# A change to a kernel

A Trainium2 kernel in raw Bass. Each change is traced through the code before it is run; then its result is given, and at the end why.

## The inputs

From the reference program:

~~~python
D_MODEL = 1024
BATCH = 1
SEQ = 512
DEPTH = 1
NORM_EPS = 1e-6
NEG_INF = -1e30
TOP_BONUS = 1e9
NUM_BUCKETS = 32
T5_MAX_DISTANCE = 128
NSA_HEADS = 8
NSA_KV_GROUPS = 2
NSA_HEAD_DIM = 64
CMP_LEN = 32
CMP_STRIDE = 16
SEL_BLOCK = 64
SEL_TOPK = 16
WINDOW = 512
NSA_Q_BLOCK = 128
NSA_WIDTH = NSA_HEADS * NSA_HEAD_DIM
NSA_KV_WIDTH = NSA_KV_GROUPS * NSA_HEAD_DIM
N_NSA_BRANCH = 3
GLA_HEADS = 4
GLA_KEY_DIM = 64
GLA_VAL_DIM = 128
GLA_GATE_RANK = 16
GLA_GATE_TAU = 16.0
GLA_CHUNK = 64
MOBA_HEADS = 8
MOBA_HEAD_DIM = 64
MOBA_BLOCK = 256
MOBA_TOPK = 3
MOBA_Q_BLOCK = 32
MOBA_WIDTH = MOBA_HEADS * MOBA_HEAD_DIM
N_BRANCHES = 3
FFN_HIDDEN = ((8 * D_MODEL + 3 * 256 - 1) // (3 * 256)) * 256
D_IN = sum(SPLIT_SIZES)
kernel_name = 'hybrid_nsa_gla_moba_block'
_drawn_inputs = setup_inputs
def setup_inputs(seed: int = 0) -> dict:
    key = jax.random.key(seed)
    ks = jax.random.split(key, 22)
    L, dk = DEPTH, NSA_HEAD_DIM
    def nrm(k, shape, scale):
        return jax.random.normal(k, shape, jnp.float32) * scale
    return {
        'x': nrm(ks[0], (BATCH, SEQ, D_MODEL), 1.0),
        'rel_bias': nrm(ks[1], (NUM_BUCKETS, NSA_HEADS + MOBA_HEADS), 0.2),
        'norm_mix_pre': 1.0 + nrm(ks[2], (L, D_MODEL), 0.02),
        'norm_mix_post': 1.0 + nrm(ks[3], (L, D_MODEL), 0.02),
        'norm_ffn_pre': 1.0 + nrm(ks[4], (L, D_MODEL), 0.02),
        'norm_ffn_post': 1.0 + nrm(ks[5], (L, D_MODEL), 0.02),
        'w_in': nrm(ks[6], (L, D_MODEL, D_IN), D_MODEL ** -0.5),
        'nsa_pe_k': nrm(ks[7], (L, CMP_LEN, dk), 0.1),
        'nsa_pe_v': nrm(ks[8], (L, CMP_LEN, dk), 0.1),
        'nsa_cmp_k_w1': nrm(ks[9], (L, CMP_LEN * dk, dk), (CMP_LEN * dk) ** -0.5),
        'nsa_cmp_k_w2': nrm(ks[10], (L, dk, dk), dk ** -0.5),
        'nsa_cmp_v_w1': nrm(ks[11], (L, CMP_LEN * dk, dk), (CMP_LEN * dk) ** -0.5),
        'nsa_cmp_v_w2': nrm(ks[12], (L, dk, dk), dk ** -0.5),
        'gla_gate_w2': nrm(ks[13], (L, GLA_GATE_RANK, GLA_HEADS * GLA_KEY_DIM), GLA_GATE_RANK ** -0.5),
        'gla_gate_b': nrm(ks[14], (L, GLA_HEADS * GLA_KEY_DIM), 0.1),
        'gla_norm': 1.0 + nrm(ks[15], (L, GLA_VAL_DIM), 0.02),
        'w_branch_a': nrm(ks[16], (L, NSA_WIDTH, D_MODEL), NSA_WIDTH ** -0.5),
        'w_branch_b': nrm(ks[17], (L, GLA_HEADS * GLA_VAL_DIM, D_MODEL), (GLA_HEADS * GLA_VAL_DIM) ** -0.5),
        'w_branch_c': nrm(ks[18], (L, MOBA_WIDTH, D_MODEL), MOBA_WIDTH ** -0.5),
        'w_out': nrm(ks[19], (L, D_MODEL, D_MODEL), D_MODEL ** -0.5),
        'w_ffn_in': nrm(ks[20], (L, D_MODEL, 2 * FFN_HIDDEN), D_MODEL ** -0.5),
        'w_ffn_out': nrm(ks[21], (L, FFN_HIDDEN, D_MODEL), FFN_HIDDEN ** -0.5),
    }
def setup_inputs(seed=0):
    import zlib
    import numpy as np
    out = dict(_drawn_inputs(seed))
    spreads = {}
    factors = {'norm_mix_post': 3.635,
     'norm_ffn_pre': 3.462,
     'norm_ffn_post': 16.234,
     'nsa_pe_k': 34.768,
     'gla_norm': 3.809,
     'rel_bias': 2.716,
     'nsa_pe_v': 4.48}
    for name, (base, spread) in spreads.items():
        noise = np.random.default_rng([zlib.crc32(name.encode()), seed]).standard_normal(out[name].shape)
        drawn = base * np.exp(spread * noise) if base else spread * noise
        out[name] = jnp.asarray(drawn.astype(out[name].dtype))
    for name, factor in factors.items():
        out[name] = (out[name] * factor).astype(out[name].dtype)
    return out
~~~

## The kernel

This version passes the check below. Parts that the changes do not touch are left out, as marked.

~~~python
from contextlib import ExitStack
import numpy as np
import concourse.bass as bass
from concourse import mybir
F32 = mybir.dt.float32
F32R = mybir.dt.float32r
BF16 = mybir.dt.bfloat16
U16 = mybir.dt.uint16
U8 = mybir.dt.uint8
ALU = mybir.AluOpType
ACT = mybir.ActivationFunctionType
AX = mybir.AxisListType
P = 128
SEQ, D = 512, 1024
NT = SEQ // P
KD = D // P
HID = 2816
NF = HID // P
EPS = 1e-6
# ... lines 20 to 52 left out
Z_ORDER = [(0, 1), (1, 1), (0, 0), (1, 0), (2, 1), (3, 1), (2, 0), (3, 0)]
# ... lines 54 to 64 left out
FIRST_MOBA = STRAIGHT.index(("cq", 0))
# ... lines 66 to 81 left out
def single_bank_chunks():
    index = {}
    for c, (kind, j) in enumerate(STRAIGHT):
        if kind not in ("bv", "br", "nx", "cv"):
            index[c] = len(index)
    return index
# ... lines 88 to 91 left out
C_O = STRAIGHT.index(("kc", 0))
# ... lines 93 to 107 left out
def operand(p, name):
    return len(OPERANDS) * p + OPERANDS.index(name)
# ... lines 110 to 122 left out
def program(nc, wpack, small_d, rows_d, mask_d, x_d, xt_d, pre_d, out_d):
    ctx = ExitStack()
    with ctx:
        def sem(name):
            return ctx.enter_context(nc.semaphore(name))
        bank = [ctx.enter_context(nc.psum_tensor(f"bank{i}", [P, 512], F32)) for i in range(8)]
# ... lines 129 to 143 left out
        stat = at(69.5, "stat", [P, 96])
        minus_half = at(69.875, "minus_half", [P, 4])
        gsq = at(70, "gsq", [P, 512])
        headones = stat[:, 80:82]
# ... lines 148 to 163 left out
        xs = at(0, "xs", [P, NT, D])
        rb = at(16, "rb", [P, NT, P])
        junk_act = at(20, "junk_act", [P, D])
        junk_dve = at(24, "junk_dve", [P, D])
# ... lines 168 to 212 left out
        xr = at(88, "xr", [P, NT, D])
        wpost = at(104, "wpost", [P, D])
        wfpre = at(108, "wfpre", [P, D])
        x1 = at(128, "x1", [P, NT, D])
        xn = at(144, "xn", [P, 2, D])
        junk = at(152, "junk", [P, 512])
        junk_x = at(154, "junk_x", [P, D])
# ... lines 220 to 232 left out
        dn_shape = {"w": [P, 2, DOWN_PAIRS, D], "s": [P, DOWN_PAIRS, 256], "t": [P, DOWN_PAIRS, 512]}
# ... lines 234 to 244 left out
        zn = at(176, "zn", [P, 2, D])
        wfpost = at(184, "wfpost", [P, D])
        junk_z = at(24, "junk_z", [P, 512])
# ... lines 248 to 308 left out
        norm_weighted = sem("norm_weighted")
        y_full, norm_sq, norm_ms, norm_rstd, x1_ready = (sem("y_full"), sem("norm_sq"), sem("norm_ms"), sem("norm_rstd"),
# ... lines 311 to 321 left out
        dn_hi, dn_lo, dn_done, saved_out, joined_out = (sem("dn_hi"), sem("dn_lo"), sem("dn_done"), sem("saved_out"),
                                                        sem("joined_out"))
        block = ctx.enter_context(nc.Block())
        def landed(eng, slot, turn):
            eng.wait_ge(w_in[slot], 16 * (turn + 1))
        def lo_split(eng, c):
            if c < N_EARLY:
                eng.wait_ge(w_lo_dve, c + 1)
            elif c < C_MERGE:
                eng.wait_ge(w_lo_pool, c + 1 - N_EARLY)
            else:
                eng.wait_ge(w_lo_dve, count(c) + 1 - C_POOL)
        def raw_free(eng, c):
            if C_SEVEN <= c < C_FOUT:
                eng.wait_ge(op_lo, len(OPERANDS) * ((c - C_SEVEN) // 2 + 1))
            else:
                eng.wait_ge(w_hi, count(c) + 1)
                lo_split(eng, c)
        def operand_slot(eng, o):
            if o >= RING:
                eng.wait_ge(op_used, used_at(o - RING))
            else:
                eng.wait_ge(w_used, C_FIN + 4 if o < 6 else C_SEVEN)
        def operand_raw(p, name):
            c = C_SEVEN + 2 * p + (name[1] == "2")
            cols = slice(512 * (name[2] == "2"), 512 * (name[2] == "2") + 512)
            return raw[:, c % RAW_SLOTS, cols], c
        def operand_in(eng, c):
            landed(eng, c % RAW_SLOTS, c // RAW_SLOTS)
        def seven_bank(p, i):
            return bank[3 * (p % 2) + i][:, 0:256]
        def width_of(c):
            return NX_W * len(NX_K[c]) if c < len(NX_K) else CHUNK
        def split_weights(c):
            return extra.get(c) or (wh[:, c % SPLIT_SLOTS, :], wl[:, c % SPLIT_SLOTS, :])
        def slot_free(eng, c):
            if c < N_FIRST:
                return
            if c in (C_OUT + 4, C_OUT + 5, C_FIN, C_FIN + 1):
                eng.wait_ge(pv_done, len(UNITS))
            elif c in (C_FIN + 2, C_FIN + 3):
                eng.wait_ge(d_ml, KD)
            elif c in (C_OUT + 6, C_OUT + 7):
                eng.wait_ge(w_used, c - 3)
            elif c in (C_FIN + 4, C_FIN + 5):
                eng.wait_ge(w_used, C_OUT + 8)
            elif c in (C_FOUT, C_FOUT + 1):
                eng.wait_ge(op_used, used_at(operand(N_PAIRS - 2, "a22")))
            else:
                eng.wait_ge(w_used, count(c) - SPLIT_SLOTS + 1)
        def split_act(k):
            return ash[k % 2][:, :], asl[k % 2][:, :]
        def summed(eng, name, g):
            eng.wait_ge(part_sum, 4 + DOWN_SUMS.index((name, g)) + 1)
        def down_left(name, g, low=False):
            if name in ("s1", "s2", "s4"):
                return (dn_low if low else dn)[name, g][:, :, :]
            pairs = (act_low if low else act)[:, F_DOWN + 2 * DOWN_PAIRS * g:F_DOWN + 2 * DOWN_PAIRS * (g + 1), :]
            row, col = {"a11": (0, 0), "a12": (0, 1), "a21": (1, 0), "s3": (1, 0), "a22": (1, 1)}[name]
            return pairs.rearrange("p (j k) n -> p j k n", k=2)[:, :, col, 256 * row:256 * row + 256]
        def down_right(name, g, low=False):
            if name in ("t1", "t2", "t4"):
                return (dn_low if low else dn)[name, g][:, :, :]
            row, col = {"b11": (0, 0), "b12": (0, 1), "t3": (0, 1), "b21": (1, 0), "b22": (1, 1)}[name]
# ... lines 386 to 391 stand in the diff
            if t < NT - 1:
                eng.wait_ge(tm_done, 3 * group + t + 1)
            else:
                eng.wait_ge(w_used, c + 1)
        def y_part_done(eng, t, half):
            if 2 * t + half < 2 * NT - 1:
                eng.wait_ge(y_full, 2 * t + half + 1)
            else:
                eng.wait_ge(w_used, C_OUT + 8)
        def aux_full(eng, name):
            eng.wait_ge(aux_done, AUX_AT[name] + 1)
        def aux_out(eng, name):
            eng.wait_ge(aux_free[AUX_AT[name] % 2], AUX_AT[name] // 2 + 1)
        def aux_bank(name):
            return bank[6 + AUX_AT[name] % 2]
        def kx_part(kx, ps, kv, odd, g):
            return (kx[64 * odd:64 * odd + 64, kv, :, 32 * g:32 * g + 32],
                    ps[64 * g:64 * g + 64, :].rearrange("p (n l o) -> p l n o", l=8, o=2)[:, :, :, odd])
        def pe_cols(kv):
            at_ = (S_PEK, S_PEV)[kv]
            return small[:, at_:at_ + 32].rearrange("p (l c) -> p l c", c=4)
        def rstd(t):
            return stat[:, 4 + t:5 + t]
        def single_bank(c):
            return bank[4 + (SINGLE[c] + 1) % 2]
        def slot_of(kind, j=0):
            return STRAIGHT.index((kind, j))
        def head_column(n):
            return 4 * (n % 2) + n // 2 if n < 8 else n
        def query(n):
            return aqs[:, n, :] if n < 8 else cqs[:, n - 8, :]
        def keys(br, n):
            if br == "m":
                return cks[:, n - 8, :], ckx[:, n % 2, :]
            kv = 2 * (br == "w") + n % 2
            return ak[:, kv, 0, :], ak[:, kv, 1, :]
        def values(br, n, j):
            return cv[:, j, n - 8, :] if br == "m" else av[:, j, 2 * (br == "w") + n % 2, :]
        def probs(u):
            i = UNITS[u][2]
            return sc[:, u // 4 % 3, P_AT[i]:P_AT[i] + P * (i + 1)]
        def stat_of(u, k):
            i = UNITS[u][2]
            return ast[:, u // 4 % 3, k, i:i + 1]
        def far_bias(eng, n):
            h = head_column(n)
            eng.tensor_copy(fullb[:, n % 2, 0:256], small[:, S_FAR + h:S_FAR + h + 1].broadcast_to([P, 256])).then_inc(bias_far, 1)
        def score_bank(u):
            return bank[u % 2]
        def gate_bank(f):
            return bank[6 + f % 2]
# ... lines 443 to 465 left out
        def attention_act(sa, hi):
            sa.wait_ge(near_out, 32)
            for u in range(STEPS):
                if u < len(UNITS):
                    sa.wait_ge(s_max, u + 1)
                    sa.activation(probs(u), probs(u), ACT.Exp, bias=stat_of(u, 0), scale=-1.0,
# ... lines 472 to 508 left out
        def compressed_scores(ve, link):
            aux_out(ve, "cbias")
            by_head = cmpb[:, :, :].rearrange("p q (a r) -> p (q a) r", a=2)
            for t in range(NT):
# ... lines 513 to 515 left out
                link(ve.tensor_tensor(mine, both[:, :, 0, :], by_head[:, :, 24 - 8 * t:56 - 8 * t], ALU.add))
                ve.tensor_tensor(mine, mine, both[:, :, 1, :], ALU.add).then_inc(tm_free[t], 1)
            for t in range(NT):
                ve.wait_ge(tm_free[t], 5)
            link(ve.tensor_reduce(cst[:, 0, :], pcs[:, :, :], AX.X, ALU.max))
            link(ve.tensor_scalar(cst[:, 0, :], cst[:, 0, :], -1e29, None, ALU.max))
            ve.tensor_tensor(pcs[:, :, :], pcs[:, :, :], cst[:, 0, :].unsqueeze(2).broadcast_to([P, 32, 32]),
                             ALU.subtract).then_inc(cs_sub, 1)
        def compressed_probs(ve, link):
            ve.wait_ge(cs_exp, 1)
            link(ve.tensor_reduce(cst[:, 1, :], pcs[:, :, :], AX.X, ALU.add))
            link(ve.tensor_scalar(cst[:, 1, :], cst[:, 1, :], 1e-20, None, ALU.max))
            link(ve.reciprocal(cst[:, 2, :], cst[:, 1, :]))
            ve.wait_ge(gate_ready, 1)
            link(ve.tensor_tensor(cst[:, 3, :].rearrange("p (t h) -> p t h", t=NT),
                                  cst[:, 2, :].rearrange("p (t h) -> p t h", t=NT),
                                  gate[:, :, :].rearrange("p t (h b) -> p t h b", b=3)[:, :, :, 0], ALU.mult))
            ve.wait_ge(ob_out, 32)
            for g in range(2):
                for copy in range(2):
                    at_ = 64 * g + 32 * copy
                    ve.tensor_tensor(pcs2[:, :, :, at_:at_ + 32],
                                     pcs[:, :, :].rearrange("p (t g q) n -> p q t g n", t=NT, g=2)[:, :, :, g, :],
                                     cst[:, 3, :].rearrange("p (t g q) -> p q t g", t=NT, g=2)[:, :, :, g:g + 1]
                                     .broadcast_to([P, 4, NT, 32]), ALU.mult).then_inc(cs_prob, 1)
# ... lines 541 to 546 left out
        def attention_dve(ve, link, lo, stacked_low):
            ve.wait_ge(ob_out, 32)
            ve.wait_ge(near_out, 32)
            for u in range(STEPS):
                if u < len(UNITS):
# ... lines 552 to 559 left out
                    ve.tensor_tensor_reduce(probs(u), score_bank(u)[:, 0:n], fullb[:, k % 2, 512 - n:512],
                                            -1.0, 3e38, ALU.add, ALU.min, stat_of(u, 0)).then_inc(s_max, 1)
# ... lines 562 to 569 left out
                if u % 4 == 0 and 0 <= H < len(PASSES):
# ... lines 571 to 577 left out
                    else:
                        g = 3 * head_column(n) + (1 if br == "s" else 2)
                        link(ve.reciprocal(mine[:, 3, :], mine[:, 1, :]))
                        ve.tensor_tensor(mine[:, 2, :], mine[:, 3, :], gate[:, :, g], ALU.mult).then_inc(s_rcp, 1)
# ... lines 582 to 588 left out
                if n is not None:
                    part = head_rows(n)[0]
                    ve.wait_ge(head_part, n + 1)
                    ve.tensor_tensor(part, output_bank(n)[0:64, :], part, ALU.add).then_inc(head_sum, 1)
# ... lines 593 to 706 left out
        def _(sp):
# ... lines 708 to 827 left out
            for m in range(2):
                product_done(sp, 1, m)
            sp.dma_start(wfpost[:, :], rows_d[2, :, :]).then_inc(posts_in, 16)
            for t in range(NT):
                cols = slice(0, D) if t < NT - 1 else slice(0, 512)
# ... lines 833 to 836 left out
        def _(pool):
# ... lines 838 to 853 left out
            for t in range(NT):
                pool.wait_ge(ms_ready, t + 1)
                pool.tensor_tensor(stat[:, 4 + t:5 + t], stat[:, t:t + 1], minus_half[:, 0:1], ALU.pow).then_inc(rstd_ready, 1)
# ... lines 857 to 863 left out
            def scale(u):
                n = P * (UNITS[u][2] + 1)
                pool.wait_ge(s_rcp, u // 4 + 1)
                pool.tensor_tensor(probs(u), probs(u), stat_of(u, 2).broadcast_to([P, n]), ALU.mult).then_inc(s_prob, 1)
# ... lines 868 to 871 left out
            for c in range(C_MERGE):
# ... lines 873 to 878 left out
                if 0 <= k < NT:
                    pool.wait_ge(o_ms, k + 1)
                    pool.tensor_tensor(stat[:, 32 + 4 * k:36 + 4 * k], stat[:, 16 + 4 * k:20 + 4 * k],
                                       minus_half[:, 0:4], ALU.pow).then_inc(o_rstd, 1)
            for u in range(len(UNITS) + 8):
                if u < len(UNITS):
                    scale(u)
# ... lines 886 to 890 left out
            def y_power(t):
                pool.wait_ge(norm_ms, t + 1)
                pool.tensor_tensor(stat[:, 8 + t:9 + t], stat[:, 4 + t:5 + t], minus_half[:, 0:1],
                                   ALU.pow).then_inc(norm_rstd, 1)
            def x_power(t):
                pool.wait_ge(x_ms, t + 1)
                pool.tensor_tensor(stat[:, 24 + t:25 + t], stat[:, 20 + t:21 + t], minus_half[:, 0:1],
# ... lines 898 to 901 left out
            for t in range(NT):
                pool.wait_ge(norm_ms, NT + t + 1)
                pool.tensor_tensor(stat[:, 40 + t:41 + t], stat[:, 36 + t:37 + t], minus_half[:, 0:1],
                                   ALU.pow).then_inc(norm_rstd, 1)
        @block.scalar
        def _(sa):
            sa.dma_start(pre[:, :], pre_d[:, :]).then_inc(pre_in, 16)
            sa.wait_ge(zeros_ready, 3)
            sa.activation(stat[:, 90:91], minus_half[:, 0:1], ACT.Copy)
# ... lines 911 to 917 left out
            def input_hi(k):
                sa.wait_ge(xT_in[XT_PART[k]], 16 * XT_PART.count(XT_PART[k]))
                sa.activation(xwh[:, k, :], xT[:, k, :], ACT.Copy, scale=pre[:, k:k + 1]).then_inc(xw_hi, 1)
            def x_squares_in(t):
# ... lines 922 to 924 left out
                sa.activation(junk_act[:, :], xs[:, t, :], ACT.Square, accum_out=stat[:, 12 + t:13 + t]).then_inc(sq_act, 1)
# ... lines 926 to 947 left out
            for c in range(len(NX_K) - 1, C_MERGE):
                kind, j = STRAIGHT[c]
                if kind == "nx":
                    sa.wait_ge(rstd_ready, NT)
                    for t in range(NT):
                        tile_done(sa, c, 0, t)
                        sa.activation(agx[:, t, :], bank[t][:, 2 * P:NX_W], ACT.Copy, scale=rstd(t)).then_inc(agx_ready, 1)
# ... lines 955 to 971 left out
                elif kind in ("ks", "kw", "aq", "cq", "ck"):
                    first, second, factor = stacked(kind, j)
                    for hi_, _, of in (first, second):
                        sa.activation(hi_, of(ps), ACT.Copy, scale=factor).then_inc(s_hi, 1)
# ... lines 976 to 983 left out
                elif kind == "nx":
                    for t in range(NT):
                        sa.activation(av[:, t, :, 0:64], bank[t][:, 0:256].rearrange("p (h d) -> p h d", d=64),
                                      ACT.Copy, scale=rstd(t)).then_inc(v_hi, 1)
# ... lines 988 to 992 left out
                if c == 3:
# ... lines 994 to 997 left out
                    sa.activation(zz[:, 0, :], zz[:, 0, :], ACT.Exp, scale=-1.0).then_inc(softplus, 1)
                    sa.wait_ge(softplus, 2)
                    sa.activation(gate[:, :, :], agx[:, :, 16:40], ACT.Exp, scale=-1.0).then_inc(gate_exp, 1)
# ... lines 1001 to 1027 left out
                if C_O <= c < C_O + NT:
# ... lines 1029 to 1032 left out
                    sa.activation(gsq[:, :], bank[t][:, :], ACT.Square).then_inc(o_sq, 1)
# ... lines 1034 to 1042 left out
                if c == C_O + 4:
                    for t in range(NT):
                        sa.wait_ge(ot_full, t + 1)
                        sa.activation(obh[:, :, P * t:P * t + P], bank[t][:, :].rearrange("p (h c) -> p h c", h=4),
                                      ACT.Copy, scale=small[:, S_GNORM:S_GNORM + 1]).then_inc(ot_hi, 1)
                    sa.wait_ge(hid_step, 1)
                    sa.activation(ghid[:, 3, :], ghid[:, 2, :], ACT.Exp, scale=-1.0).then_inc(hid_step, 1)
# ... lines 1050 to 1081 left out
            def y_squares(t, half):
                y_part_done(sa, t, half)
                if 2 * t + half > 0:
                    sa.wait_ge(norm_sq, 2 * t + half)
                sa.activation(junk[:, :], bank[4 * (1 - half) + t][:, :], ACT.Square,
                              accum_out=stat[:, 48 + 2 * t + half:49 + 2 * t + half]).then_inc(norm_sq, 1)
            def x_squares(t):
# ... lines 1089 to 1091 left out
                sa.activation(junk_x[:, :], x1[:, t, :], ACT.Square,
                              accum_out=stat[:, 28 + t:29 + t]).then_inc(x_sq, 1)
# ... lines 1094 to 1123 left out
            def operand_hi(p, name):
# ... lines 1125 to 1131 left out
                else:
                    source = ops[o % RING][:, :]
                    sa.wait_ge(op_sum, 4 * p + ("s1", "s2", "s4", "s3").index(name) + 1)
# ... lines 1135 to 1169 left out
                    hi(C_FOUT)
                    hi(C_FOUT + 1)
                operand_hi(p + 1, "s1")
                operand_hi(p + 1, "a12")
                part_copy(p, 2)
                operand_hi(p + 1, "s2")
                operand_hi(p + 1, "s4")
                operand_hi(p + 1, "s3")
                part_copy(p, 3)
                if p % 2 == 0:
                    sa.wait_ge(y_out, p + 1)
                    sa.activation(gated[:, 0, :], gated[:, 0, :], ACT.Silu).then_inc(g_sig, 1)
                operand_hi(p + 1, "a22")
                if p % 2 == 0:
                    sa.wait_ge(c22_out, p + 1)
                    sa.activation(gated[:, 1, 256:512], gated[:, 1, 256:512], ACT.Silu).then_inc(g_sig, 1)
            act_hi(1)
            for k in range(2, F_DOWN):
                act_hi(k)
                hi(C_FOUT + k)
            def down_high(o):
                i, g = divmod(o, 2)
                left, right = DOWN[i]
                if left[0] == "s":
                    summed(sa, left, g)
                else:
                    sa.wait_ge(f_free, NF + 2)
                if o < 4:
                    lo_split(sa, C_DOWN - 4 + o)
                else:
                    sa.wait_ge(dn_done, operand_done(o - 4))
                sa.activation(dnh_left[o % 4][:, :, :], down_left(left, g), ACT.Copy)
                if right[0] == "t":
                    summed(sa, right, g)
                else:
                    sa.wait_ge(load_in[g], 48)
                if o < 2:
                    sa.wait_ge(a_lo, 6 + 3 * o)
                elif o < 4:
                    sa.wait_ge(w_used, count(C_DOWN - 1) + 1)
                sa.activation(dnh_right[o % 4][:, :, :], down_right(right, g), ACT.Copy).then_inc(dn_hi, 1)
            def keep(i, b):
                sa.wait_ge(dn_done, i + 1)
                if i < 2:
                    sa.wait_ge(w_used, count(C_DOWN - 2) + 1)
                sa.activation(kept[i][:, :], bank[b][:, :], ACT.Copy).then_inc(saved_out, 1)
            def copy_out(i, m, b):
                product_done(sa, i, m)
                if i == 5:
                    sa.wait_ge(joined_out, m + 1)
# ... lines 1220 to 1231 stand in the diff
            for i, b in enumerate((2, 3, 4, 5)):
                keep(i, b)
            down_high(2)
            down_high(3)
            down_high(4)
            copy_out(0, 0, 2)
            copy_out(0, 1, 3)
            down_high(5)
            down_high(6)
            copy_out(1, 0, 4)
            copy_out(1, 1, 5)
            for o in range(7, 12):
                down_high(o)
            z_square(0, 1)
            z_square(1, 1)
            down_high(12)
            z_square(0, 0)
            z_square(1, 0)
            down_high(13)
            copy_out(5, 0, 2)
            copy_out(5, 1, 3)
            z_square(2, 1)
            z_square(3, 1)
            z_square(2, 0)
            z_square(3, 0)
            sa.wait_ge(out_ready, NT + 1)
            sa.dma_start(out_d[0, (NT - 1) * P:NT * P, 512:1024], x1[:, NT - 1, 512:1024]).then_inc(stored, 16)
        @block.vector
        def _(ve):
            chain = [0]
            def link(ins):
                chain[0] += 1
                ins.then_inc(dchain, 1)
                ve.wait_ge(dchain, chain[0])
            def x_sum(t):
                ve.wait_ge(load_in[t], 16)
                link(ve.tensor_tensor_reduce(junk_dve[:, :], xs[:, t, :], xs[:, t, :], 1.0, 0.0, ALU.mult, ALU.add,
                                             stat[:, 12 + t:13 + t]))
            def x_average(t):
                if t:
                    ve.wait_ge(sq_act, t)
                ve.tensor_scalar(stat[:, t:t + 1], stat[:, 12 + t:13 + t], 1.0 / D, EPS, ALU.mult,
                                 ALU.add).then_inc(ms_ready, 1)
            def input_lo(k):
                ve.wait_ge(xw_hi, k + 1)
                ve.scalar_tensor_tensor(out=xwl[:, k, :], in0=xT[:, k, :], scalar=pre[:, k:k + 1],
                                        in1=xwh[:, k, :].bitcast(F32), op0=ALU.mult,
                                        op1=ALU.subtract).then_inc(xw_lo, 1)
            def normal(k):
                ve.scalar_tensor_tensor(out=xT[:, k, :], in0=xT[:, k, :], scalar=pre[:, k:k + 1], in1=rrow[:, :],
                                        op0=ALU.mult, op1=ALU.mult).then_inc(hn_ready, 1)
# ... lines 1283 to 1291 left out
            link(ve.memset(gsq[:, 0:P], 0.0))
# ... lines 1293 to 1310 left out
            ve.tensor_copy(rb[:, :, :], stat[:, 4:8].unsqueeze(2).broadcast_to([P, NT, P])).then_inc(rb_ready, 1)
# ... lines 1312 to 1339 left out
            def gla_mul(l):
# ... lines 1341 to 1348 left out
                ve.tensor_tensor(z[:, :, 0, :], z[:, :, 0, :], level_view(gk[:, :], s)[:, :, 0, :],
                                 ALU.mult).then_inc(z_ready, 1)
                for odd in range(2):
                    rows = slice(64 * odd, 64 * odd + 64)
                    later = "p (g n u s) -> p g n u s"
                    ve.tensor_tensor(qblock[rows, l % 2, :, odd, :].rearrange("p g (n s) -> p g n s", s=s),
                                     zz[rows, l % 2, :].rearrange(later, g=8, u=2, s=s)[:, :, :, 1, :],
                                     gq[rows, :].rearrange(later, g=8, u=2, s=s)[:, :, :, 1, :],
                                     ALU.mult).then_inc(z_ready, 1)
# ... lines 1358 to 1379 left out
            def stacked_low(c):
# ... lines 1381 to 1383 left out
                for half, (hi_, lo_, of) in enumerate((first, second)):
                    ve.wait_ge(s_hi, 8 + 2 * order.index((kind, j)) + half + 1)
                    ins = ve.scalar_tensor_tensor(out=lo_, in0=of(single_bank(c)), scalar=factor,
                                                  in1=hi_.bitcast(F32), op0=ALU.mult, op1=ALU.subtract)
                ins.then_inc(s_free[SINGLE[c] % 2], 1)
            def hidden_rows(c):
# ... lines 1390 to 1392 left out
                link(ve.tensor_copy(ghid[:, 1 + kv, 0:66], ps[0:64, 66:132]))
                link(ve.tensor_tensor(ghid[:, 4 + kv, 0:66], ps[0:64, 0:66], ghid[:, 1 + kv, 0:66], ALU.add))
                ve.tensor_scalar(ghid[:, 0, 64 * kv:64 * kv + 64], ghid[:, 4 + kv, 0:64],
                                 ghid[:, 4 + kv, 64:65], None, ALU.add).then_inc(s_free[SINGLE[c] % 2], 1)
            for c in range(C_MERGE):
# ... lines 1398 to 1400 left out
                if c == 9:
                    ve.wait_ge(gate_exp, 1)
                    g2 = gate[:, :, :].rearrange("p t g -> p (t g)")
                    link(ve.tensor_scalar(g2, g2, 1.0, None, ALU.add))
# ... lines 1405 to 1411 left out
                if kind == "bq":
                    ve.wait_ge(w_used, c + 1)
                    ve.scalar_tensor_tensor(out=gq[:, 512 * j:512 * j + 512], in0=ps[:, :], scalar=0.125,
                                            in1=rrow[:, :], op0=ALU.mult, op1=ALU.mult).then_inc(done, 1)
                elif kind == "bk":
                    ve.wait_ge(w_used, c + 1)
                    ve.tensor_tensor(gk[:, 512 * j:512 * j + 512], ps[:, :], rrow[:, :], ALU.mult).then_inc(done, 1)
                elif kind in ("kc", "vc"):
# ... lines 1420 to 1422 left out
                    for odd, g in KX_PARTS:
                        dst, src = kx_part(kxl, ps, kv, odd, g)
                        ins = ve.tensor_tensor(dst, src, kx_part(kxh, ps, kv, odd, g)[0].bitcast(F32), ALU.subtract)
# ... lines 1426 to 1428 left out
                elif kind == "nx" and j == 2:
                    for t in range(NT):
                        ve.wait_ge(v_hi, t + 1)
                        ve.scalar_tensor_tensor(out=av[:, t, :, 64:128],
                                                in0=bank[t][:, 0:256].rearrange("p (h d) -> p h d", d=64),
                                                scalar=rstd(t), in1=av[:, t, :, 0:64].bitcast(F32), op0=ALU.mult,
# ... lines 1435 to 1441 left out
                if c == 3:
                    for k in range(2):
                        aux_full(ve, f"z{k}")
                        ve.tensor_tensor(gz[:, 512 * k:512 * k + 512].rearrange("p (t n) -> p t n", t=2),
                                         aux_bank(f"z{k}")[:, :].rearrange("p (t n) -> p t n", t=2),
                                         small[:, S_GB:S_GB + 256].unsqueeze(1).broadcast_to([P, 2, 256]),
                                         ALU.add).then_inc(aux_free[AUX_AT[f"z{k}"] % 2], 1)
# ... lines 1449 to 1484 left out
                if c == 9:
                    ve.wait_ge(kd_sub, 4)
                    ve.tensor_tensor(kd[:, :], kd[:, :], gk[:, :], ALU.mult).then_inc(kd_ready, 1)
                if c == 10:
                    ve.tensor_tensor(qb[:, :], qb[:, :], gq[:, :], ALU.mult).then_inc(kd_ready, 1)
                if c == 13:
                    ve.tensor_tensor(zz[:, 1, :], gq[:, :], gk[:, :], ALU.mult).then_inc(qk_ready, 1)
                    gla_pick(6)
                    for odd in range(2):
                        link(ve.memset(headones[:, odd:odd + 1], 0.0))
# ... lines 1495 to 1501 left out
                if 12 <= c < 15:
# ... lines 1503 to 1506 left out
                    for p in range(2):
                        for odd in range(2):
# ... lines 1509 to 1511 left out
                            else:
                                ins = ve.scalar_tensor_tensor(out=state[rows, t, p, cols], in0=state[rows, t - 1, p, cols],
                                                              scalar=ebl[rows, 4 * p + t:4 * p + t + 1],
                                                              in1=ps_s[rows, p, cols], op0=ALU.mult, op1=ALU.add)
                            ins.then_inc(st_out, 1)
                    ve.wait_ge(st_out, 4 * t + 4)
                if C_O <= c < C_O + NT:
                    t = c - C_O
                    ve.wait_ge(o_sq, t + 1)
                    link(ve.tensor_reduce(stat[:, 64 + 4 * t:68 + 4 * t],
                                          gsq[:, :].rearrange("p (h c) -> p h c", h=4), AX.X, ALU.add))
                    ve.tensor_scalar(stat[:, 16 + 4 * t:20 + 4 * t], stat[:, 64 + 4 * t:68 + 4 * t], 1.0 / 128, EPS,
                                     ALU.mult, ALU.add).then_inc(o_ms, 1)
# ... lines 1525 to 1529 left out
                    for h in range(4):
                        ins = ve.scalar_tensor_tensor(out=gr[:, t, P * h:P * h + P], in0=ps_o[:, P * h:P * h + P],
                                                      scalar=stat[:, 32 + 4 * t + h:33 + 4 * t + h],
                                                      in1=gr[:, t, P * h:P * h + P], op0=ALU.mult, op1=ALU.mult)
                    ins.then_inc(o_out, 1)
                if c == C_O + 4:
                    for t in range(NT):
                        ve.wait_ge(ot_hi, t + 1)
                        ve.scalar_tensor_tensor(out=obl[:, :, P * t:P * t + P],
                                                in0=bank[t][:, :].rearrange("p (h c) -> p h c", h=4),
                                                scalar=small[:, S_GNORM:S_GNORM + 1],
                                                in1=obh[:, :, P * t:P * t + P].bitcast(F32), op0=ALU.mult,
# ... lines 1542 to 1544 left out
                    link(ve.tensor_tensor(ghid[:, 1, :], ghid[:, 0, :], ghid[:, 0, :], ALU.mult))
                    link(ve.tensor_scalar(ghid[:, 1, :], ghid[:, 1, :], GELU_3, GELU_1, ALU.mult, ALU.add))
                    link(ve.tensor_tensor(ghid[:, 2, :], ghid[:, 1, :], ghid[:, 0, :], ALU.mult))
                    ve.tensor_scalar(ghid[:, 2, :], ghid[:, 2, :], -80.0, None, ALU.max).then_inc(hid_step, 1)
                    ve.wait_ge(hid_step, 2)
                    link(ve.tensor_scalar(ghid[:, 3, :], ghid[:, 3, :], 1.0, None, ALU.add))
                    link(ve.reciprocal(ghid[:, 3, :], ghid[:, 3, :]))
                    ve.tensor_tensor(ghid[:, 5, :], ghid[:, 3, :], ghid[:, 0, :], ALU.mult).then_inc(hid_step, 1)
                if c == C_O + 6:
                    aux_full(ve, "cmp")
                    ps_c = aux_bank("cmp")
                    link(ve.tensor_copy(ckc[0:64, 0, :], ps_c[0:64, 0:64]))
# ... lines 1557 to 1560 left out
                    for g in range(2):
                        for copy in range(2):
                            rows = slice(64 * g + 32 * copy, 64 * g + 32 * copy + 32)
                            values_c = ps_c[32 * g:32 * g + 32, 64:128]
                            link(ve.tensor_copy(cvv[g][rows, 0:64], values_c))
# ... lines 1566 to 1570 left out
                if c == FIRST_MOBA:
                    compressed_scores(ve, link)
                if c == FIRST_MOBA + 1:
                    compressed_probs(ve, link)
# ... lines 1575 to 1583 left out
            attention_dve(ve, link, lo, stacked_low)
            for s in range(N_GATES):
# ... lines 1586 to 1598 left out
                ve.tensor_tensor(m if b == 0 else prod[:, :], sig[:, s % 2, :], bank[PRODUCT_BANKS[s % 6]][:, :],
                                 ALU.mult).then_inc(d_free, 1)
                if b > 0:
                    ve.wait_ge(d_free, s + 1)
                    ve.tensor_tensor(m, m, prod[:, :], ALU.add).then_inc(d_acc, 1)
# ... lines 1604 to 1608 left out
            def y_mean(t):
                ve.wait_ge(norm_sq, 2 * t + 2)
                link(ve.tensor_tensor(stat[:, t:t + 1], stat[:, 48 + 2 * t:49 + 2 * t],
                                      stat[:, 49 + 2 * t:50 + 2 * t], ALU.add))
                ve.tensor_scalar(stat[:, 4 + t:5 + t], stat[:, t:t + 1], 1.0 / D, EPS, ALU.mult,
                                 ALU.add).then_inc(norm_ms, 1)
            ve.wait_ge(xr_in, 16 * NT)
            ve.wait_ge(posts_in, 32)
            def weighted(t, half):
                ve.wait_ge(norm_sq, 2 * t + half + 1)
                cols = slice(512 * half, 512 * half + 512)
                ve.tensor_tensor(x1[:, t, cols], bank[4 * (1 - half) + t][:, :], wpost[:, cols], ALU.mult).then_inc(norm_weighted, 1)
            def residual(t):
                ve.wait_ge(norm_rstd, t + 1)
                ve.wait_ge(norm_weighted, 2 * t + 2)
                ve.scalar_tensor_tensor(out=x1[:, t, :], in0=x1[:, t, :], scalar=stat[:, 8 + t:9 + t],
                                        in1=xr[:, t, :], op0=ALU.mult, op1=ALU.add).then_inc(x1_ready, 1)
            def x_mean(t):
                ve.wait_ge(x_sq, t + 1)
                ve.tensor_scalar(stat[:, 20 + t:21 + t], stat[:, 28 + t:29 + t], 1.0 / D, EPS, ALU.mult,
                                 ALU.add).then_inc(x_ms, 1)
            def normalised(t):
                ve.wait_ge(x_rstd, t + 1)
                ve.wait_ge(x1_ready, t + 1)
                ve.scalar_tensor_tensor(out=xn[:, t % 2, :], in0=x1[:, t, :], scalar=stat[:, 24 + t:25 + t],
                                        in1=wfpre[:, :], op0=ALU.mult, op1=ALU.mult).then_inc(n_ready, 1)
# ... lines 1635 to 1653 left out
            def plain(f):
# ... lines 1655 to 1657 left out
                ve.tensor_tensor(act[:, f, :], silu[:, f % 2, :], up[:, :], ALU.mult).then_inc(f_free, 1)
            def whole(i, k, tokens):
                rows, cols = slice(4 * k, 4 * k + 4), slice(256 * tokens, 256 * tokens + 256)
                link(ve.tensor_tensor(halves[i][:, :, :], hh[:, rows, cols].bitcast(F32),
                                      hl[:, rows, cols].bitcast(F32), ALU.add))
# ... lines 1663 to 1669 left out
            def operand_sum(p, name):
# ... lines 1671 to 1676 left out
                if name == "s1":
                    for n in ("a11", "a21"):
                        operand_in(ve, a[n][1])
                    ins = ve.tensor_tensor(out, a["a21"][0], a["a22"][0], ALU.add)
                elif name == "s2":
                    ve.wait_ge(op_sum, 4 * p + 1)
                    ins = ve.tensor_tensor(out, ops[operand(p, "s1") % RING][:, :], a["a11"][0], ALU.subtract)
                elif name == "s4":
                    ve.wait_ge(op_sum, 4 * p + 2)
                    ins = ve.tensor_tensor(out, a["a12"][0], ops[operand(p, "s2") % RING][:, :], ALU.subtract)
                else:
                    ins = ve.tensor_tensor(out, a["a11"][0], a["a21"][0], ALU.subtract)
# ... lines 1689 to 1697 left out
            def joined(p, i):
                out = gated if p % 2 == 0 else upper
                if i == 0:
# ... lines 1701 to 1703 left out
                    ve.tensor_tensor(to, seven_bank(p, 2), part[:, p % 2, 0, :], ALU.add).then_inc(z_out_, 1)
                elif i == 1:
# ... lines 1706 to 1708 left out
                    ve.tensor_tensor(to, seven_bank(p, 1), part[:, p % 2, 2, :], ALU.add).then_inc(y_out, 1)
                else:
                    ve.wait_ge(part_out, 4 * p + 4)
                    to = gated[:, 1, 256:512] if p % 2 == 0 else upper[:, 2, :]
                    ve.tensor_tensor(to, part[:, p % 2, 3, :], part[:, p % 2, 1, :], ALU.add).then_inc(c22_out, 1)
            def first_act(p):
# ... lines 1715 to 1718 left out
                ve.tensor_tensor(act[:, f, :], gated[:, 0, :], upper[:, 0:2, :].rearrange("p a n -> p (a n)"),
                                 ALU.mult).then_inc(f_free, 1)
            def second_act(p):
# ... lines 1722 to 1724 left out
                ve.tensor_tensor(act[:, f, 256:512], gated[:, 1, 256:512], upper[:, 2, :], ALU.mult)
            def last_act(p):
# ... lines 1727 to 1729 left out
                ve.tensor_tensor(act[:, f, 0:256], gated[:, 1, 0:256], seven_bank(p, 0), ALU.mult).then_inc(x_out[1], 1)
# ... lines 1731 to 1797 left out
            def down_sum(name, g):
# ... lines 1799 to 1805 left out
                if name == "s1":
                    ins = ve.tensor_tensor(a["s1"], a["a21"], a["a22"], ALU.add)
                elif name == "s2":
                    summed(ve, "s1", g)
                    ins = ve.tensor_tensor(a["s2"], a["s1"], a["a11"], ALU.subtract)
                elif name == "s3":
                    ins = ve.tensor_tensor(a["a21"], a["a11"], a["a21"], ALU.subtract)
                elif name == "s4":
                    summed(ve, "s2", g)
                    ins = ve.tensor_tensor(a["s4"], a["a12"], a["s2"], ALU.subtract)
                elif name == "t1":
                    ins = ve.tensor_tensor(b["t1"], b["b12"], b["b11"], ALU.subtract)
                elif name == "t3":
                    ins = ve.tensor_tensor(b["b12"], b["b22"], b["b12"], ALU.subtract)
                elif name == "t2":
                    summed(ve, "t1", g)
                    ins = ve.tensor_tensor(b["t2"], b["b22"], b["t1"], ALU.subtract)
                else:
                    summed(ve, "t2", g)
                    ins = ve.tensor_tensor(b["t4"], b["b21"], b["t2"], ALU.subtract)
# ... lines 1826 to 1828 left out
                left, right = DOWN[i]
                ve.wait_ge(dn_hi, o + 1)
                ve.wait_ge(part_sum, 4 + len(DOWN_SUMS))
                ve.tensor_tensor(down_left(left, g, True), down_left(left, g), dnh_left[o % 4][:, :, :].bitcast(F32),
                                 ALU.subtract)
                ve.tensor_tensor(down_right(right, g, True), down_right(right, g),
                                 dnh_right[o % 4][:, :, :].bitcast(F32), ALU.subtract).then_inc(dn_lo, 1)
            def first_into_c11(m):
                ve.wait_ge(saved_out, 4 + m + 1)
                ve.tensor_tensor(bank[m][:, :], bank[m][:, :], copied[m][:, :], ALU.add).then_inc(joined_out, 1)
            def fifth_into_c22(m):
                ve.wait_ge(saved_out, 4 + 3 + m)
                ve.tensor_tensor(bank[6 + m][:, :], bank[6 + m][:, :], copied[2 + m][:, :], ALU.add).then_inc(joined_out, 1)
            def sixth_into_c12(m):
                ve.wait_ge(saved_out, 3 + m)
                product_done(ve, 2, m)
                ve.tensor_tensor(kept[2 + m][:, :], bank[2 + m][:, :], kept[2 + m][:, :], ALU.add).then_inc(joined_out, 1)
            def c12(m):
                product_done(ve, 3, m)
                ve.wait_ge(joined_out, 5 + m)
                ve.tensor_tensor(bank[4 + m][:, :], bank[4 + m][:, :], kept[2 + m][:, :], ALU.add).then_inc(joined_out, 1)
            def plain_into_c21(m):
                ve.wait_ge(saved_out, 4 + 5 + m)
                ve.tensor_tensor(bank[2 + m][:, :], bank[2 + m][:, :], kept[m][:, :], ALU.add).then_inc(joined_out, 1)
            def c22(m):
                ve.wait_ge(joined_out, 3 + m)
                ve.tensor_tensor(bank[6 + m][:, :], bank[6 + m][:, :], copied[m][:, :], ALU.add).then_inc(joined_out, 1)
            between = {2: DOWN_SUMS[0:2], 3: DOWN_SUMS[2:5], 4: DOWN_SUMS[5:8], 5: DOWN_SUMS[8:10], 6: DOWN_SUMS[10:12],
                       7: DOWN_SUMS[12:14], 8: DOWN_SUMS[14:16]}
            for k in range(2, F_DOWN):
                act_lo(k)
                lo(C_FOUT + k)
                for name, g in between.get(k, ()):
                    down_sum(name, g)
            for o in range(5):
                down_low(o)
            first_into_c11(0)
            first_into_c11(1)
            down_low(5)
            down_low(6)
            fifth_into_c22(0)
            fifth_into_c22(1)
            down_low(7)
            down_low(8)
            sixth_into_c12(0)
            sixth_into_c12(1)
            down_low(9)
            down_low(10)
            c12(0)
            c12(1)
# ... lines 1879 to 1890 stand in the diff
                ve.wait_ge(norm_rstd, NT + t + 1)
                ve.wait_ge(norm_weighted, 2 * NT + (3, 4, 7, 8)[t])
                ve.scalar_tensor_tensor(out=x1[:, t, cols], in0=zn[:, t % 2, cols], scalar=stat[:, 40 + t:41 + t],
                                        in1=x1[:, t, cols], op0=ALU.mult, op1=ALU.add).then_inc(out_ready, 1)
            ve.wait_ge(posts_in, 48)
            z_weight(0, 1)
            z_weight(1, 1)
            down_low(12)
            z_weight(0, 0)
            z_mean(0)
            z_weight(1, 0)
# ... lines 1902 to 1909 stand in the diff
            ve.wait_ge(out_ready, 2)
            z_weight(2, 1)
            z_weight(3, 1)
            z_weight(2, 0)
            z_mean(2)
            z_out(2, slice(0, D))
            z_weight(3, 0)
            z_mean(3)
            z_out(3, slice(0, 512))
            z_out(3, slice(512, D))
        @block.tensor
        def _(te):
            mm = nc.tensor.matmul
            def three(out, lh, ll, rh, rl, start, stop):
                mm(out, ll, rh, start=start, stop=False, skip_group_check=True)
                mm(out, lh, rl, start=False, stop=False, skip_group_check=True)
                return mm(out, lh, rh, start=False, stop=stop, skip_group_check=True)
            def feature_major(out, c, ks=range(KD), x=(hh, hl)):
                high, low = split_weights(c)
                for k in ks:
                    cols = slice(k * P, k * P + P)
                    last = three(out, high[:, cols], low[:, cols], x[0][:, k, :], x[1][:, k, :], k == 0, k == KD - 1)
                return last
            def first_products(k, parts, t):
                j, i = NX_OF[k]
                high, low = split_weights(j)
                cols = slice(i * NX_W, i * NX_W + NX_W)
                for part in parts:
                    x, weights = {"both": (xwh, high), "x_lo": (xwl, high), "w_lo": (xwh, low)}[part]
                    last = mm(bank[t][:, 0:NX_W], x[:, k, t * P:t * P + P], weights[:, cols],
                              start=part == "both" and k == 0, stop=part == "w_lo" and k == KD - 1,
                              skip_group_check=True)
                return last
            te.wait_ge(dchain, 1)
            for _ in range(WARM):
                mm(bank[7][:, 0:P], gsq[:, 0:P], gsq[:, 0:P], start=True, stop=True)
            te.wait_ge(const_ready, 1)
            for k in range(KD):
                j, i = NX_OF[k]
                if i == 0:
                    te.wait_ge(w_hi, j + 1)
                te.wait_ge(xw_hi, k + 1)
                if k < KD - 1:
                    for t in range(NT):
                        first_products(k, ("both",), t)
                    te.wait_ge(xw_lo, k + 1)
                    for t in range(NT):
                        first_products(k, ("x_lo",), t)
                    if i == 0:
                        lo_split(te, j)
                    for t in range(NT):
                        first_products(k, ("w_lo",), t)
                else:
                    te.wait_ge(xw_lo, KD)
                    for t in range(NT):
                        last = first_products(k, ("both", "x_lo", "w_lo"), t)
                        if t < NT - 1:
                            last.then_inc(tm_done, 1)
            last.then_inc(w_used, 3)
            def aux_free_for(name):
                n = AUX_AT[name]
# ... lines 1971 to 2294 left out
            def down_block(i, g, m):
# ... lines 2296 to 2301 left out
                if g == 0:
# ... lines 2303 to 2306 left out
                    else:
                        te.wait_ge(joined_out, (1, 5, 9)[i - 4] + m)
# ... lines 2309 to 2324 left out
def pack_weights(a):
# ... lines 2326 to 2349 left out
    for n in range(KD):
        for b in range(3):
            out.append(tiles(w[:, M_G + D * b + P * n:M_G + D * b + P * n + P]))
# ... lines 2353 to 2360 left out
    for q, half in OUT_ORDER:
# ... lines 2362 to 2387 left out
def kernel(**inputs):
# ... lines 2389 to 2391 left out
    rows = np.stack([np.broadcast_to(a[n][0], (P, D)) for n in
# ... lines 2393 to 2401 left out
    args.append(nc.dram_tensor("x_out", (1, SEQ, D), F32, kind="ExternalOutput").ap())
    program(nc, *args)
    return run_bass_kernel_spmd(nc, [arrays], core_ids=[0]).results[0]["x_out"]
~~~

## The check

Each version is built for the chip and then run in the instruction-level simulator with its race detector on. The run must end, and the outputs must be finite and agree with the reference within bounds. A version can fail by a data race, a semaphore race, a deadlock, NaN or inf, wrong values, a read of memory that it has not written, or a refusal by the build. The simulator fills memory that was never written with NaN and refuses most reads of bytes that still belong to an earlier tile.

## Change 1, to the kernel above

~~~diff
--- before.py
+++ after.py
@@ -386,6 +386,11 @@
             return (dn_low if low else dn)["sw", g][:, row, :, 512 * col:512 * col + 512]
         def product_done(eng, i, m):
             eng.wait_ge(dn_done, N_PLAIN + block_of(i, 1, m) + 1)
+        def z_complete(eng, t, half):
+            if half == 1:
+                eng.wait_ge(joined_out, (7 + t, 9 + t)[t // 2])
+            else:
+                product_done(eng, (4, 6)[t // 2], t % 2)
         def single_out(eng, c):
             eng.wait_ge(s_free[SINGLE[c] % 2], SINGLE[c] // 2 + 1)
         def tile_done(eng, c, group, t):
@@ -1220,12 +1225,9 @@
                 sa.activation(copied[2 * (i == 1) + m][:, :], bank[b][:, :], ACT.Copy).then_inc(saved_out, 1)
             def z_square(t, half):
                 n = Z_ORDER.index((t, half))
-                if half == 1:
-                    sa.wait_ge(joined_out, (7 + t, 9 + t)[t // 2])
-                else:
-                    product_done(sa, (4, 6)[t // 2], t % 2)
+                z_complete(sa, t, half)
                 sa.wait_ge(norm_sq, 2 * NT + n)
-                sa.activation(junk_z[:, :], bank[4 * half + t][:, :], ACT.Square,
+                sa.activation(junk_z[:, :], bank[4 * half + t][:, :], ACT.Square, scale=D ** -0.5,
                               accum_out=stat[:, 56 + 2 * t + half:57 + 2 * t + half]).then_inc(norm_sq, 1)
             down_high(0)
             down_high(1)
@@ -1879,12 +1881,10 @@
             down_low(11)
             def z_mean(t):
                 ve.wait_ge(norm_sq, 2 * NT + Z_ORDER.index((t, 0)) + 1)
-                link(ve.tensor_tensor(stat[:, t:t + 1], stat[:, 56 + 2 * t:57 + 2 * t],
-                                      stat[:, 57 + 2 * t:58 + 2 * t], ALU.add))
-                ve.tensor_scalar(stat[:, 36 + t:37 + t], stat[:, t:t + 1], 1.0 / D, EPS, ALU.mult,
-                                 ALU.add).then_inc(norm_ms, 1)
+                ve.tensor_scalar(stat[:, 36 + t:37 + t], stat[:, 56 + 2 * t:57 + 2 * t], stat[:, 57 + 2 * t:58 + 2 * t], EPS,
+                                 ALU.add, ALU.add).then_inc(norm_ms, 1)
             def z_weight(t, half):
-                ve.wait_ge(norm_sq, 2 * NT + Z_ORDER.index((t, half)) + 1)
+                z_complete(ve, t, half)
                 cols = slice(512 * half, 512 * half + 512)
                 ve.tensor_tensor(zn[:, t % 2, cols], bank[4 * half + t][:, :], wfpost[:, cols], ALU.mult).then_inc(norm_weighted, 1)
             def z_out(t, cols):
@@ -1902,8 +1902,8 @@
             z_mean(1)
             down_low(13)
             z_out(0, slice(0, D))
+            plain_into_c21(0)
             z_out(1, slice(0, D))
-            plain_into_c21(0)
             plain_into_c21(1)
             c22(0)
             c22(1)
~~~

### Trace

1. The hunks, in order.
- Hunk 1 adds `z_complete(eng, t, half)`: for half 1 a wait on `joined_out` at `(7 + t, 9 + t)[t // 2]`, for half 0 `product_done`, a wait on `dn_done`.
- Hunk 2, `z_square` on ScalarE: the inline waits become `z_complete(sa, t, half)`; the Square gains `scale=D ** -0.5`. Touches `bank[4 * half + t]`, `junk_z`, `stat[:, 56:64]`, `norm_sq`.
- Hunk 3a, `z_mean` on VectorE: the linked add into `stat[:, t]` and the `tensor_scalar` merge into one `tensor_scalar` with five operands after the output. Touches `stat[:, 36 + t]`, `stat[:, 56 + 2t]`, `stat[:, 57 + 2t]`, `norm_ms`, `dchain`.
- Hunk 3b, `z_weight` on VectorE: the wait on `norm_sq` becomes `z_complete(ve, t, half)`. Touches `bank[4 * half + t]`, `zn`, `norm_weighted`.
- Hunk 4 moves `plain_into_c21(0)` ahead of `z_out(1, slice(0, D))`. Touches `bank[2]`, `kept[0]`, `joined_out`, `saved_out`.

2. Hunk 1 values. Half 1: t = 0 gives 7, t = 1 gives 8, t = 2 gives 11, t = 3 gives 12. The printed increments of `joined_out` on VectorE run: `first_into_c11` 1, 2; `fifth_into_c22` 3, 4; `sixth_into_c12` 5, 6; `c12` 7, 8; `plain_into_c21` 9, 10; `c22` 11, 12. So `c12(0)` finishes `bank[4]`, `c12(1)` `bank[5]`, `c22(0)` `bank[6]`, `c22(1)` `bank[7]`, matching `bank[4 + t]`. Half 0 waits for product 4 (t = 0, 1) or product 6 (t = 2, 3). On ScalarE these waits equal the removed ones.

3. Hunk 2, the scale. The Trainium skill, page "ScalarE: Activation LUTs", states that an ACTIVATE computes func(scale * in + bias), with an immediate scale allowed. With D = 1024 the scale is 1/32, a power of two, so each square is x²/1024 and the two accumulators sum to the mean square. That replaces the removed `1.0 / D`; the arithmetic is consistent.

4. Hunk 3a, the operand list. Every printed `tensor_scalar` has the form out, in, scalar, scalar, op, op: `ve.tensor_scalar(stat[:, 4 + t:5 + t], stat[:, t:t + 1], 1.0 / D, EPS, ALU.mult, ALU.add)`. The new call passes out `stat[:, 36 + t:37 + t]`, in `stat[:, 56 + 2 * t:57 + 2 * t]`, scalar `stat[:, 57 + 2 * t:58 + 2 * t]`, scalar `EPS`, `ALU.add`, `ALU.add`. That is six arguments, so step 1's count holds and the form fits: (a + b) + EPS. The pointer scalar is fp32, [128, 1], in SBUF, and starts at partition 0 as the input does. It is a legal operand.

5. Hunk 3a, the data dependency. `z_mean(t)` waits for `norm_sq >= 8 + Z_ORDER.index((t, 0)) + 1`: t = 0 gives 11, t = 1 gives 12, t = 2 gives 15, t = 3 gives 16. The squares are chained by `sa.wait_ge(norm_sq, 2 * NT + n)`, so 11 covers n = 0 to 2, which include (0, 1) and (0, 0), columns 57 and 56. At 16 all eight are done. Both reads are covered. The removed `link` guarded only `stat[:, t]`, which is no longer used here. `chain` is counted at build time, so later links stay consistent.

6. Hunk 3b, the old order. The removed line, `ve.wait_ge(norm_sq, 2 * NT + Z_ORDER.index((t, half)) + 1)`, held the VectorE read of `bank[4 * half + t]` until ScalarE's Square of that same bank had completed: values 9, 10, 11, 12, 13, 14, 15, 16 in `Z_ORDER`. The wait did two jobs: it carried the producer's completion, and it kept the two readers apart. Does `z_complete` keep both?

7. First trip, (0, 1), `bank[4]`. The producer side holds: `joined_out >= 7` is `c12(0)`'s completion. ScalarE reaches `z_square(0, 1)` after `down_high(11)`, waits for `joined_out >= 7` and `norm_sq >= 8`, and reads `bank[4][:, :]`, all 128 partitions and 512 columns. VectorE runs `c12(0)`, `c12(1)`, `down_low(11)`, the wait on `posts_in` at 48, then `z_weight(0, 1)`. `down_low(11)` waits for `dn_hi >= 12`, the increment of `down_high(11)`. That is the ScalarE instruction just before the Square, so it does not order the Square before the multiply. In the other direction, `z_square` waits on nothing that `z_weight` increments: `norm_weighted` is waited on only by VectorE in the printed lines. The two reads of `bank[4]` are unordered, and both are released by the end of `down_high(11)`.

8. Do two reads conflict? The Trainium skill, page "PSUM — Partial Sum Buffer", states that two different engines on one bank and quadrant at once raise `PSUM_COLLISION`, a ScalarE read against a VectorE read included, and that colliding readers mostly get wrong data. Both instructions cover all four quadrants of `bank[4]`. This is a PSUM bank conflict that no semaphore prevents.

9. Middle trips. (1, 1), `bank[5]`: the same gap as step 7. (0, 0), `bank[0]`: VectorE passes `down_low(12)`, which needs `dn_hi >= 13`; `down_high(12)` precedes `z_square(0, 0)`, so again nothing orders the pair, and both wait on the same `product_done(.., 4, 0)`. (1, 0), `bank[1]`: `z_mean(0)` waits for 11 only, while the Square of `bank[1]` raises the count to 12. Both engines move from `bank[0]` to `bank[1]` close together.

10. Last trips. (2, 1) and (3, 1): ScalarE is released by `c22(0)` and `c22(1)` at 11 and 12, and VectorE reads `bank[6]` and `bank[7]` right after them. (3, 0), `bank[3]`: `z_mean(2)` waits for 15, the Square raises 16, so the pair is unordered. All eight pairs lack an order.

11. Can the new waits hang? On VectorE the `joined_out` values 7, 8, 11, 12 come from instructions earlier in its own queue. The `dn_done` waits were already implied through `norm_sq`, since ScalarE made the same waits first. No new cycle arises. The `dn_done` increments stand in lines left out.

12. Hunk 4. `plain_into_c21(0)` waits for `saved_out >= 9`, the ninth increment, `copy_out(5, 0, 2)`, which ScalarE issues after `z_square(1, 0)` and `down_high(13)`. It still follows `c12(1)` and precedes `plain_into_c21(1)`, so it remains increment 9. Its neighbours `z_out(0)` and `z_out(1)` touch `x1`, `zn` and `stat`, not `bank[2]` or `kept[0]`. `z_out(1)` keeps its waits on `norm_rstd >= 6` and `norm_weighted >= 12`, and `out_ready` keeps its order. The swap shares no bytes and changes no count.

13. Weighing. The scale, the merged `tensor_scalar` and the reorder check out in steps 3 to 5 and 12. The fault is the loss of the `norm_sq` wait in `z_weight`: ScalarE's Square and VectorE's multiply read one PSUM bank with no order, first on `bank[4]` at (0, 1), then on seven more banks. The lack of order holds on every schedule. The remaining doubt is whether the race detector reports a read against a read; the Trainium skill does not say. The forecast is a failure by PSUM bank conflict, a data race, met before any wrong value reaches the output.

Verdict before the run: it fails with a data race (chance of passing: 17 in 100).

### Result

The version failed with a data race.

~~~text
PsumBankConflict: PSUM bank conflict (core 0): DVE READ(bank4) and the earlier Activation READ(bank4) both use PSUM bank 4, partitions 0-31, and nothing orders them: the earlier instruction is Activation instruction #791 and engine DVE is only synchronized with Activation instructions through #790.
Prior Instruction I-3201 : ACT Activation wait:S[norm_sq]>=8 out=[dt.float32@junk_z_198_set:[[512, 128], [1, 512]], dt.float32@stat_62_set+57:[[96, 128], [1, 1]]] in=[dt.float32@bank4_set:[[512, 128], [1, 512]], 0, 0.03125, 0] func=ActivationFunctionType.Square  update:S[norm_sq]++1
Current Instruction I-5599 : DVE TensorTensor wait:S[joined_out]>=7 out=[dt.float32@zn_196_set+512:[[2048, 128], [1, 512]]] in=[dt.float32@bank4_set:[[512, 128], [1, 512]], dt.float32@wfpost_197_set+512:[[1024, 128], [1, 512]]] op=AluOpType.mult  update:S[norm_weighted]++1
~~~

## Trying a fix

Steps 6 to 8 found this: DVE I-5599, released by `joined_out` >= 7, and Activation I-3201 (#791) read `bank[4]`, with DVE synchronized only through #790. `z_weight` must wait for the matching Square's `norm_sq` count, which already carries the producer; that one line serves all eight pairs.

~~~diff
--- before.py
+++ after.py
@@ -1885,5 +1885,5 @@
                                  ALU.add, ALU.add).then_inc(norm_ms, 1)
             def z_weight(t, half):
-                z_complete(ve, t, half)
+                ve.wait_ge(norm_sq, 2 * NT + Z_ORDER.index((t, half)) + 1)
                 cols = slice(512 * half, 512 * half + 512)
                 ve.tensor_tensor(zn[:, t % 2, cols], bank[4 * half + t][:, :], wfpost[:, cols], ALU.mult).then_inc(norm_weighted, 1)
~~~

Counts 9 to 16 place each multiply after the Square of its own bank, and through ScalarE's `z_complete` after the bank's last write. Each Square that `z_weight` waits for needs only VectorE work placed ahead of that `z_weight`, so no cycle forms. The scale, the merged `tensor_scalar` and the moved `plain_into_c21(0)` stay. The remaining risk is a fault they hid, such as a hazard that the removed `link` covered; the printed waits on `norm_weighted`, `out_ready` and `joined_out` cover the printed ones. Chance of passing: 93 in 100.

The patched version passed the check.

The pass confirms that the restored wait orders the `bank[4]` pair and that no fault is reported behind it; the patched version was not run on a chip. That ScalarE's `z_complete` follows the last write for half 0 rests on the `dn_done` increments and on the banks of the products, which stand in lines left out. It cures the fault and gives up `z_weight`'s release by the bank's writer alone, so the multiply cannot overlap its Square, and `z_complete` now serves ScalarE only. The scale, the merged `tensor_scalar` and the moved `plain_into_c21(0)` passed together; no run tested one alone.

## Why change 1 failed

The rule comes from the Trainium skill, page "PSUM — Partial Sum Buffer": two engines may not use one bank and quadrant at once, reads against reads included. Before the change, the `norm_sq` wait in `z_weight` kept each multiply behind ScalarE's Square of the same bank. By that page a run of the failing version on a chip would be harmed when the reads overlap: status 1004, and mostly wrong data for the readers.

The trace in hindsight. Step 7 found the unordered reads at (0, 1), and step 8 supplied the rule that decided it. Step 4 is false where it gives every printed `tensor_scalar` two scalars and two ops: `ve.tensor_scalar(ghid[:, 2, :], ghid[:, 2, :], -80.0, None, ALU.max)` has one of each; its reading of the new call stands. The result settles step 13's doubt: the detector reports a read against a read on one PSUM bank. Step 7 assumed no other waits in left-out lines, and step 12 assumed no shared bytes in allocations that are left out; step 11 named the `dn_done` increments as left out. The seven further pairs of steps 9 and 10, of which (2, 0) is counted but not traced, were not reported, since the run stopped at the first; the restored wait orders them in the patched version.

To carry over. When a wait before a PSUM read is swapped for a wait on the bank's writer alone, check whether the old wait also kept ScalarE and VectorE apart on that bank. Two readers on different engines need an order too when they use one bank and quadrant.
